# A change to a kernel

A Trainium2 kernel in Tile for eight cores. Each change is traced through the code before it is run; then its result is given, and at the end why.

## The inputs

From the reference program:

~~~python
D_MODEL = 1024
BATCH = 1
SEQ = 1024
DEPTH = 1
D_MIX = D_MODEL
A_HEADS = 8
A_HEAD_DIM = 64
D_A = A_HEADS * A_HEAD_DIM
B_GROUPS = 8
B_GROUP_DIM = 64
D_B = B_GROUPS * B_GROUP_DIM
D_IN = 2 * D_A + D_B
CHUNK = 128
N_EXPERTS = 64
TOP_K = 8
N_EXPERT_GROUPS = 8
TOPK_GROUPS = 4
D_EXPERT = 256
D_SHARED = 256
ROUTED_SCALE = 2.5
EXPERT_BLOCK = 128
EPS = 1e-6
kernel_name = "hybrid_sgu_fnet_moe_encoder"
_drawn_inputs = setup_float32
def setup_float32(seed: int = 0) -> dict:
    key = jax.random.key(0)
    ks = jax.random.split(key, 22)
    f32 = jnp.float32
    L = DEPTH
    def nrm(k, shape, scale):
        return jax.random.normal(k, shape, f32) * scale
    return {
        "x": jax.random.normal(ks[0], (BATCH, SEQ, D_MODEL), f32),
        "norm1_g": 1.0 + nrm(ks[1], (L, D_MODEL), 0.01),
        "w_in": nrm(ks[2], (L, D_MODEL, D_IN), D_MODEL ** -0.5),
        "sgu_ln_g": 1.0 + nrm(ks[3], (L, D_A), 0.01),
        "sgu_ln_b": nrm(ks[4], (L, D_A), 0.02),
        "w_spatial": nrm(ks[5], (L, A_HEADS, CHUNK, CHUNK), CHUNK ** -0.5),
        "b_spatial": 1.0 + nrm(ks[6], (L, A_HEADS, CHUNK), 0.01),
        "out_norm_a_g": 1.0 + nrm(ks[7], (L, D_A), 0.01),
        "out_norm_b_g": 1.0 + nrm(ks[8], (L, D_B), 0.01),
        "w_out": nrm(ks[9], (L, D_MIX, D_MODEL), D_MIX ** -0.5),
        "norm2_g": 1.0 + nrm(ks[10], (L, D_MODEL), 0.01),
        "w_router": nrm(ks[11], (L, D_MODEL, N_EXPERTS), D_MODEL ** -0.5),
        "router_bias": nrm(ks[12], (L, N_EXPERTS), 0.01),
        "w_gate": nrm(ks[13], (L, N_EXPERTS, D_MODEL, D_EXPERT), D_MODEL ** -0.5),
        "w_up": nrm(ks[14], (L, N_EXPERTS, D_MODEL, D_EXPERT), D_MODEL ** -0.5),
        "w_down": nrm(ks[15], (L, N_EXPERTS, D_EXPERT, D_MODEL), D_EXPERT ** -0.5),
        "ws_gate": nrm(ks[16], (L, D_MODEL, D_SHARED), D_MODEL ** -0.5),
        "ws_up": nrm(ks[17], (L, D_MODEL, D_SHARED), D_MODEL ** -0.5),
        "ws_down": nrm(ks[18], (L, D_SHARED, D_MODEL), D_SHARED ** -0.5),
        "final_norm_g": 1.0 + nrm(ks[19], (D_MODEL,), 0.01),
    }
def setup_float32(seed=0):
    import zlib
    import numpy as np
    out = dict(_drawn_inputs(seed))
    spreads = {}
    factors = {}
    for name, (base, spread) in spreads.items():
        noise = np.random.default_rng([zlib.crc32(name.encode()), seed]).standard_normal(out[name].shape)
        drawn = base * np.exp(spread * noise) if base else spread * noise
        out[name] = __import__('jax').numpy.asarray(drawn.astype(out[name].dtype))
    for name, factor in factors.items():
        out[name] = (out[name] * factor).astype(out[name].dtype)
    return out
def setup_inputs():
    return {k: jnp.asarray(v).astype(jnp.bfloat16) for k, v in setup_float32(0).items()}
~~~

## The kernel

This version passes the check below.

~~~python
import ml_dtypes
import numpy as np
from concourse import bass, mybir
from concourse.libnrt import PhysicalAddress, get_dma_mask_from_physical, logical_to_physical_core_id
BF = mybir.dt.bfloat16
F16 = mybir.dt.float16
F32 = mybir.dt.float32
I32 = mybir.dt.int32
U32 = mybir.dt.uint32
OP = mybir.AluOpType
AF = mybir.ActivationFunctionType
AX = mybir.AxisListType
ALL = ("core_a", "core_b", "hbm")
G8 = [list(range(8))]
EPS = 1e-6
CAP = 256
CC = CAP // 16
NB = CAP // 128
def input_shard_spec():
    return {
        "x": (None, ALL, None),
        "w_gate": (None, ALL, None, None),
        "w_up": (None, ALL, None, None),
        "w_down": (None, ALL, None, None),
    }
def _tables():
    bf = ml_dtypes.bfloat16
    k = np.arange(1024)
    ang = 2 * np.pi * ((k[:, None] * k[None, :]) % 1024) / 1024.0
    C, S = np.cos(ang) / 16.0, np.sin(ang) / 16.0
    dft = np.zeros((8, 128, 8, 256), np.float32)
    for c in range(8):
        for t in range(8):
            dft[c, :, t, 0:128] = C[t * 128:(t + 1) * 128, c * 128:(c + 1) * 128]
            dft[c, :, t, 128:256] = S[t * 128:(t + 1) * 128, c * 128:(c + 1) * 128]
    d = np.arange(64)
    a64 = 2 * np.pi * ((d[:, None] * d[None, :]) % 64) / 64.0
    cd = np.kron(np.eye(2), np.cos(a64)) / 16.0
    sd = -np.kron(np.eye(2), np.sin(a64)) / 16.0
    i = np.arange(128)
    ident = np.eye(128)
    upper = (i[:, None] < i[None, :]).astype(np.float32)
    ones = np.ones((128, 128))
    rep = (i[:, None] % 16 == i[None, :] % 16).astype(np.float32)
    cst = np.concatenate([ident, cd, sd, upper, ones, rep], axis=1).astype(np.float16)
    sel = np.zeros((8, 512), np.float32)
    for h in range(8):
        sel[h, h * 64:(h + 1) * 64] = 1
    fc = np.zeros((128, 128), np.float32)
    fc[:, 0:16] = np.arange(16)[None, :]
    tri = (np.arange(8)[None, :] < np.arange(8)[:, None]).astype(np.float32)
    fc[:, 16:80] = tri.reshape(1, 64)
    fc[:, 80:88] = i[:, None] + 128 * np.arange(8)[None, :] + 1
    fc[:, 88:96] = (i[:, None] // 16 == np.arange(8)[None, :])
    fc[:, 96] = 1025 + i
    fc[:, 97] = 1153 + i
    fc[:, 98:114] = np.arange(16)[None, :] - 256
    return dft.astype(np.float16), cst, sel.astype(bf), fc
def kernel(tc, ins, outs):
    nc = tc.nc
    dft_np, cst_np, sel_np, fc_np = _tables()
    dft_d = nc.inline_tensor(dft_np, name="dft_tab")
    cst_d = nc.inline_tensor(cst_np, name="cst_tab")
    sel_d = nc.inline_tensor(sel_np, name="sel_tab")
    fc_d = nc.inline_tensor(fc_np, name="fc_tab")
    part = nc.dram_tensor("part", [1280, 1024], BF)
    dall = nc.dram_tensor("dall", [8, 128, 1024], F16)
    pid = nc.sync.partition_id()
    V, S, T, P, SY = nc.vector, nc.scalar, nc.tensor, nc.gpsimd, nc.sync
    with tc.sbuf_pool(name="sb", bufs=1) as sb, tc.sbuf_pool(name="rot", bufs=2) as rot, \
            tc.psum_pool(name="p1", bufs=4) as p1, tc.psum_pool(name="p2", bufs=2) as p2:
        def b1(shape, dtype=F32, name="b1"):
            return p1.tile(shape, dtype, tag="b1", name=name)
        def b2(shape, dtype=F32, name="b2"):
            return p2.tile(shape, dtype, tag="b2", name=name)
        def st(shape, dtype, name):
            return sb.tile(shape, dtype, name=name)
        ph1 = tc.sbuf_pool(name="ph1", bufs=1)
        ph1p = ph1.__enter__()
        def st1(shape, dtype, name):
            return ph1p.tile(shape, dtype, name=name)
        def load_expert(e, pool, after=None):
            for lst, nm, src, shp in ((wg, "wg", "w_gate", [128, 8, 256]), (wu, "wu", "w_up", [128, 8, 256]),
                                      (wd, "wd", "w_down", [128, 2, 1024])):
                t = pool.tile(shp, BF, name="%s%d" % (nm, e))
                big(t[:], ins[src][0, e].rearrange("(k p) n -> p k n", p=128), after)
                lst.append(t)
        paced = []
        def big(out, in_, after=None):
            d = SY.dma_start(out=out, in_=in_)
            if after is not None:
                tc.add_manual_dep(d.ins, after.ins.name,
                                  mybir.DependencyInfo(mybir.DependencyClass.Sync, mybir.DependencyReason.DATA),
                                  reason="let the exchange go first")
            if len(paced) >= 3:
                tc.add_manual_dep(d.ins, paced[-3].ins.name,
                                  mybir.DependencyInfo(mybir.DependencyClass.Sync, mybir.DependencyReason.DATA),
                                  reason="pace the loads")
            paced.append(d)
        x = st([128, 1024], BF, "x")
        SY.dma_start(out=x[:], in_=ins["x"][0])
        cst = st([128, 768], F16, "cst")
        S.dma_start(out=cst[:], in_=cst_d[:, :])
        vec = st1([24, 128], BF, "vec")
        S.dma_start(out=vec[0:8, :], in_=ins["norm1_g"][0].rearrange("(k p) -> k p", p=128))
        warm = st([128, 1], F32, "warm")
        V.memset(warm[:], 0.25)
        S.activation(warm[:], warm[:], AF.Gelu)
        wtile = st([128, 512], BF, "wtile")
        V.memset(wtile[:], 0.0)
        def warm_pe(n):
            pwm = b1([128, 512])
            for i in range(n):
                T.matmul(pwm[:], lhsT=wtile[:, 0:128], rhs=wtile[:], start=(i == 0), stop=(i == n - 1))
        warm_pe(14)
        win = st1([128, 8, 1536], BF, "win")
        win_v = ins["w_in"][0].rearrange("(k p) n -> p k n", p=128)
        def load_win(c0):
            for k0 in (0, 4):
                big(win[:, k0:k0 + 4, c0:c0 + 512], win_v[:, k0:k0 + 4, c0:c0 + 512])
        load_win(1024)
        SY.dma_start(out=vec[8:16, :], in_=ins["norm2_g"][0].rearrange("(k p) -> k p", p=128))
        SY.dma_start(out=vec[16:20, :], in_=ins["out_norm_a_g"][0].rearrange("(k p) -> k p", p=128))
        SY.dma_start(out=vec[20:24, :], in_=ins["out_norm_b_g"][0].rearrange("(k p) -> k p", p=128))
        load_win(512)
        rows = st1([1, 3072], BF, "rows")
        SY.dma_start(out=rows[:, 2048:2560], in_=ins["sgu_ln_g"][0:1, :])
        SY.dma_start(out=rows[:, 2560:3072], in_=ins["sgu_ln_b"][0:1, :])
        wsp = st1([128, 8, 128], BF, "wsp")
        SY.dma_start(out=wsp[:], in_=ins["w_spatial"][0].rearrange("h p q -> p h q"))
        sel = st1([8, 512], BF, "sel")
        SY.dma_start(out=sel[:], in_=sel_d[:, :])
        bsp = st1([8, 128], BF, "bsp")
        SY.dma_start(out=bsp[:], in_=ins["b_spatial"][0])
        dft = st1([128, 8, 256], F16, "dft")
        big(dft[:], dft_d[bass.ds(pid, 1)].rearrange("o p t f -> (o p) t f"))
        big(win[:, 0:4, 0:512], win_v[:, 0:4, 0:512])
        wout = st1([128, 8, 1024], BF, "wout")
        wr = st([128, 8, 64], BF, "wr")
        rb = st([128, 64], BF, "rb")
        fc = st([128, 128], F32, "fc")
        wsgu = st([128, 8, 512], BF, "wsgu")
        wsd = st([128, 2, 1024], BF, "wsd")
        wg, wu, wd = [], [], []
        def load_rest(after):
            big(win[:, 4:8, 0:512], win_v[:, 4:8, 0:512], after)
            SY.dma_start(out=rows[:, 0:1024], in_=ins["norm2_g"][0:1, :])
            SY.dma_start(out=rows[:, 1024:2048], in_=ins["final_norm_g"][:].unsqueeze(0))
            wout_v = ins["w_out"][0].rearrange("(k p) n -> p k n", p=128)
            for k0 in (0, 2, 4, 6):
                big(wout[:, k0:k0 + 2, :], wout_v[:, k0:k0 + 2, :])
            SY.dma_start(out=wr[:], in_=ins["w_router"][0].rearrange("(k p) n -> p k n", p=128))
            SY.dma_start(out=rb[:], in_=ins["router_bias"][0].partition_broadcast(128))
            SY.dma_start(out=fc[:], in_=fc_d[:, :])
            big(wsgu[:, :, 0:256], ins["ws_gate"][0].rearrange("(k p) n -> p k n", p=128))
            big(wsgu[:, :, 256:512], ins["ws_up"][0].rearrange("(k p) n -> p k n", p=128))
            big(wsd[:], ins["ws_down"][0].rearrange("(k p) n -> p k n", p=128))
            for e in range(3):
                load_expert(e, sb)
        zero = st([128, 1024], BF, "zero")
        P.memset(zero[:], 0.0)
        ident = cst[:, 0:128]
        cdm, sdm = cst[:, 128:256], cst[:, 256:384]
        upper, ones, repm = cst[:, 384:512], cst[:, 512:640], cst[:, 640:768]
        identf = st([128, 128], F32, "identf")
        P.tensor_copy(identf[:], ident)
        wrf = st([128, 8, 64], F32, "wrf")
        identb = st([128, 128], BF, "identb")
        V.tensor_copy(identb[:], ident)
        pv = b1([128, 8], BF)
        T.transpose(pv[:], vec[0:8, :], identb[0:8, 0:8])
        gcol = st([128, 24], F32, "gcol")
        g1t = st([128, 8], F32, "g1t")
        V.tensor_copy(g1t[:], pv[:])
        g1c, g2c, gac, gbc = g1t[:], gcol[:, 8:16], gcol[:, 16:20], gcol[:, 20:24]
        mhalf_t = st([128, 1], F32, "mhalf")
        P.memset(mhalf_t[:], -0.5)
        mhalf = mhalf_t[:]
        def rstd_of(ss, n, name):
            r = st([128, 1], F32, name)
            V.tensor_scalar(r[:], ss, 1.0 / n, EPS, OP.mult, OP.add)
            P.tensor_tensor(r[:], r[:], mhalf, OP.pow)
            return r
        junk = st([128, 1024], BF, "junk")
        ss1 = st([128, 1], F32, "ss1")
        S.activation(junk[:], x[:], AF.Square, accum_out=ss1[:])
        r1 = rstd_of(ss1[:], 1024, "r1")
        xs = st1([128, 1024], F16, "xs")
        S.activation(xs[:, 0:512], x[:, 0:512], AF.Copy, scale=r1[:])
        V.tensor_scalar(xs[:, 512:1024], x[:, 512:1024], r1[:], None, OP.mult)
        px = b1([128, 8, 128], F16)
        for k in range(8):
            T.transpose(px[:, k, :], xs[:, k * 128:(k + 1) * 128], ident)
        xT = st1([128, 8, 128], F16, "xT")
        for k0 in (0, 4):
            V.tensor_tensor(xT[:, k0:k0 + 4, :], px[:, k0:k0 + 4, :],
                            g1c[:, k0:k0 + 4].unsqueeze(2).to_broadcast([128, 4, 128]), OP.mult)
        def proj(c0):
            ps = b1([128, 512])
            for k in range(8):
                T.matmul(ps[:], lhsT=xT[:, k, :], rhs=win[:, k, c0:c0 + 512], start=(k == 0), stop=(k == 7))
            return ps
        pz = proj(1024)
        zb = st1([128, 512], F16, "zb")
        S.copy(zb[:, 0:256], pz[:, 0:256])
        zcopy = V.tensor_copy(zb[:, 256:512], pz[:, 256:512])
        load_rest(zcopy)
        zall = st1([128, 8, 512], F16, "zall")
        with tc.collective(replica_groups=G8, shared_outs=[zall[:]], sems=1) as cc:
            (rs,) = cc.sems
            n = cc.remote_dma_broadcast_einops(zall[:], zb[:], remote_sem=rs, repeat="R p f -> S p R f")
            cc.wait_inc(rs, n, acquire=[zall[:]])
        g2r = st([128, 1024], BF, "g2r")
        fg = st([128, 1024], BF, "fg")
        lng = st1([128, 512], BF, "lng")
        lnb = st1([128, 512], BF, "lnb")
        oner = st1([1, 128], BF, "oner")
        V.memset(oner[:], 1.0)
        def row_bcast(i):
            dst = (lng[:], lnb[:], g2r[:, 0:512], g2r[:, 512:1024], fg[:, 0:512], fg[:, 512:1024])[i]
            c0 = (2048, 2560, 0, 512, 1024, 1536)[i]
            pr0 = b1([128, 512])
            T.matmul(pr0[:], lhsT=oner[:], rhs=rows[:, c0:c0 + 512], start=True, stop=True)
            S.copy(dst, pr0[:])
        row_bcast(0)
        row_bcast(1)
        pvv = proj(512)
        v = st1([128, 512], F32, "v")
        S.activation(v[:], pvv[:], AF.Gelu)
        wst = st1([128, 8, 128], BF, "wst")
        pw = b1([128, 8, 128], BF)
        for h_ in range(8):
            T.transpose(pw[:, h_, :], wsp[:, h_, :], identb[:])
        V.tensor_copy(wst[:], pw[:])
        pv2 = b1([128, 24], BF)
        T.transpose(pv2[:], vec[:], identb[0:24, 0:24])
        V.tensor_copy(gcol[:], pv2[:])
        bst = st([128, 6], F32, "bst")
        V.bn_stats(bst[:], v[:])
        mv = st([128, 2], F32, "mv")
        V.bn_aggr(mv[:], bst[:])
        rv = st([128, 1], F32, "rv")
        V.tensor_scalar(rv[:], mv[:, 1:2], EPS, None, OP.add)
        P.tensor_tensor(rv[:], rv[:], mhalf, OP.pow)
        vn = st1([128, 512], F32, "vn")
        V.scalar_tensor_tensor(vn[:], v[:], mv[:, 0:1], lng[:], OP.subtract, OP.mult)
        vl = st1([128, 512], F16, "vl")
        V.scalar_tensor_tensor(vl[:], vn[:], rv[:], lnb[:], OP.mult, OP.add)
        pu = proj(0)
        u = st1([128, 512], F16, "u")
        S.activation(u[:], pu[:], AF.Gelu)
        pm = b1([128, 512])
        T.matmul(pm[:], lhsT=bsp[:], rhs=sel[:], start=True, stop=False)
        for h_ in range(8):
            T.matmul(pm[:, h_ * 64:(h_ + 1) * 64], lhsT=wst[:, h_, :], rhs=vl[:, h_ * 64:(h_ + 1) * 64],
                     start=False, stop=(h_ == 7))
        ab = st1([128, 4, 256], F16, "ab")
        for j2 in range(2):
            pab = b1([128, 2, 256])
            for jj in range(2):
                j = j2 * 2 + jj
                for t in range(8):
                    T.matmul(pab[:, jj, :], lhsT=zall[:, t, j * 128:(j + 1) * 128], rhs=dft[:, t, :],
                             start=(t == 0), stop=(t == 7))
            if j2 == 0:
                V.tensor_copy(ab[:, 0:2, :], pab[:])
            else:
                S.copy(ab[:, 2:4, :], pab[:])
        ya = st1([128, 512], F16, "ya")
        V.tensor_tensor(ya[:], pm[:], u[:], OP.mult)
        pya = b1([128, 4, 128], F16)
        for j in range(4):
            T.transpose(pya[:, j, :], ya[:, j * 128:(j + 1) * 128], ident)
        yaT = st1([128, 4, 128], F16, "yaT")
        V.tensor_tensor(yaT[:], pya[:], gac.unsqueeze(2).to_broadcast([128, 4, 128]), OP.mult)
        pyb = b1([128, 4, 128])
        T.matmul(pyb[:], lhsT=cdm, rhs=ab[:, :, 0:128], start=True, stop=False)
        T.matmul(pyb[:], lhsT=sdm, rhs=ab[:, :, 128:256], start=False, stop=True)
        ybT = st1([128, 4, 128], F16, "ybT")
        V.tensor_tensor(ybT[:], pyb[:], gbc.unsqueeze(2).to_broadcast([128, 4, 128]), OP.mult)
        sqb = st1([128, 4, 128], BF, "sqb")
        S.activation(sqb[:], pyb[:], AF.Square)
        ssa = st([128, 1], F32, "ssa")
        S.activation(junk[:, 0:512], ya[:], AF.Square, accum_out=ssa[:])
        ra = rstd_of(ssa[:], 512, "ra")
        h = st([128, 1024], F32, "h")
        po = b2([128, 1024])
        for hf in range(2):
            for j in range(4):
                T.matmul(po[:, hf * 512:(hf + 1) * 512], lhsT=yaT[:, j, :],
                         rhs=wout[:, j, hf * 512:(hf + 1) * 512], start=(j == 0), stop=(j == 3))
            sl = slice(hf * 512, (hf + 1) * 512)
            V.scalar_tensor_tensor(h[:, sl], po[:, sl], ra[:], x[:, sl], OP.mult, OP.add)
        pss = b1([128, 1])
        for j in range(4):
            T.matmul(pss[:], lhsT=sqb[:, j, :], rhs=ones[:, 0:1], start=(j == 0), stop=(j == 3))
        rbn = rstd_of(pss[:], 512, "rbn")
        po2 = b2([128, 1024])
        for hf in range(2):
            for j in range(4):
                T.matmul(po2[:, hf * 512:(hf + 1) * 512], lhsT=ybT[:, j, :],
                         rhs=wout[:, 4 + j, hf * 512:(hf + 1) * 512], start=(j == 0), stop=(j == 3))
        ss2 = st([128, 2], F32, "ss2")
        for hf in range(2):
            sl = slice(hf * 512, (hf + 1) * 512)
            V.scalar_tensor_tensor(h[:, sl], po2[:, sl], rbn[:], h[:, sl], OP.mult, OP.add)
            S.activation(junk[:, sl], h[:, sl], AF.Square, accum_out=ss2[:, hf:hf + 1])
        for i in range(2, 6):
            row_bcast(i)
        P.tensor_copy(wrf[:], wr[:])
        ss2t = st([128, 1], F32, "ss2t")
        V.tensor_tensor(ss2t[:], ss2[:, 0:1], ss2[:, 1:2], OP.add)
        r2 = rstd_of(ss2t[:], 1024, "r2")
        ph1.__exit__(None, None, None)
        ph3 = tc.sbuf_pool(name="ph3", bufs=1)
        fall = ph3.__enter__().tile([128, 8, 1024], BF, name="fall")
        ph2 = tc.sbuf_pool(name="ph2", bufs=1)
        ph2p = ph2.__enter__()
        hn16 = st([128, 1024], F16, "hn16")
        for hf in range(2):
            sl = slice(hf * 512, (hf + 1) * 512)
            V.scalar_tensor_tensor(hn16[:, sl], h[:, sl], r2[:], g2r[:, sl], OP.mult, OP.mult)
        gall = st([128, 8, 8], F32, "gall")
        cc_cm = tc.collective(replica_groups=G8, shared_outs=[dall[:], gall[:]], sems=2)
        cc = cc_cm.__enter__()
        s0, s1 = cc.sems
        n0 = cc.remote_dma_broadcast_einops(dall[:].rearrange("r p f -> p r f"), hn16[:],
                                            remote_sem=s0, repeat="R p f -> S p R f")
        hnf = st([128, 8, 128], F32, "hnf")
        hnT = st([128, 8, 128], BF, "hnT")
        for hf in range(2):
            ph = b1([128, 4, 128])
            for j in range(4):
                k = hf * 4 + j
                T.transpose(ph[:, j, :], h[:, k * 128:(k + 1) * 128], identf[:])
            V.tensor_tensor(hnf[:, hf * 4:hf * 4 + 4, :], ph[:],
                            g2c[:, hf * 4:hf * 4 + 4].unsqueeze(2).to_broadcast([128, 4, 128]), OP.mult)
            P.tensor_copy(hnT[:, hf * 4:hf * 4 + 4, :], hnf[:, hf * 4:hf * 4 + 4, :])
        plg = b1([128, 64])
        for k in range(8):
            T.matmul(plg[:], lhsT=hnf[:, k, :], rhs=wrf[:, k, :], start=(k == 0), stop=(k == 7))
        sc = st([128, 8, 8], F32, "sc")
        S.activation(sc[:].rearrange("p g e -> p (g e)"), plg[:], AF.Sigmoid, scale=r2[:])
        bi = st([128, 8, 8], F32, "bi")
        V.tensor_tensor(bi[:].rearrange("p g e -> p (g e)"), sc[:].rearrange("p g e -> p (g e)"), rb[:], OP.add)
        m8 = st([128, 8, 8], F32, "m8")
        for g in range(8):
            V.max(m8[:, g, :], bi[:, g, :])
        gs = st([128, 8], F32, "gs")
        V.tensor_tensor(gs[:], m8[:, :, 0], m8[:, :, 1], OP.add)
        t4 = st([128, 8], F32, "t4")
        V.max(t4[:], gs[:])
        V.memset(t4[:, 4:8], 3e38)
        rg = st([128, 8], F32, "rg")
        V.match_replace(rg[:], t4[:], gs[:], -3e38)
        V.tensor_scalar(rg[:], rg[:], -2e38, -1e30, OP.is_ge, OP.mult)
        mk = st([128, 8, 8], F32, "mk")
        V.tensor_tensor(mk[:], bi[:], rg[:].unsqueeze(2).to_broadcast([128, 8, 8]), OP.add)
        t8 = st([128, 8], F32, "t8")
        V.max(t8[:], mk[:])
        rep = st([128, 8, 8], F32, "rep")
        V.match_replace(rep[:], t8[:], mk[:], -3e38)
        wt = st([128, 64], F32, "wt")
        wsum = st([128, 1], F32, "wsum")
        V.scalar_tensor_tensor(wt[:], rep[:].rearrange("p g e -> p (g e)"), -2e38,
                               sc[:].rearrange("p g e -> p (g e)"), OP.is_lt, OP.mult, accum_out=wsum[:])
        V.reciprocal(wsum[:], wsum[:])
        gates = st([128, 64], F32, "gates")
        gates_i = V.tensor_scalar(gates[:], wt[:], wsum[:], 2.5, OP.mult, OP.mult)
        n1 = cc.remote_dma_broadcast_einops(gall[:], gates[:], remote_sem=s1,
                                            rearrange="R p (S e) -> S p R e")
        cc.wait_inc(s0, n0, acquire=[dall[:]])
        cc.wait_inc(s1, n1, acquire=[gall[:]])
        cc_cm.__exit__(None, None, None)
        part_v = part[:, :].rearrange("(t p) f -> p t f", p=128)
        for t0 in (0, 2, 4, 6, 8):
            big(part_v[:, t0:t0 + 2, :], zero[:].unsqueeze(1).to_broadcast([128, 2, 1024]), gates_i)
        pg = b1([128, 512])
        for k in range(8):
            T.matmul(pg[:], lhsT=hnT[:, k, :], rhs=wsgu[:, k, :], start=(k == 0), stop=(k == 7))
        sg = st([128, 256], F32, "sg")
        S.activation(sg[:], pg[:, 0:256], AF.Silu, scale=r2[:])
        sh = st([128, 256], BF, "sh")
        V.scalar_tensor_tensor(sh[:], pg[:, 256:512], r2[:], sg[:], OP.mult, OP.mult)
        psh = b1([128, 2, 128], BF)
        for f in range(2):
            T.transpose(psh[:, f, :], sh[:, f * 128:(f + 1) * 128], identb[:])
        shT = st([128, 2, 128], BF, "shT")
        V.tensor_copy(shT[:], psh[:])
        psd = b2([128, 1024])
        for hf in range(2):
            for f in range(2):
                T.matmul(psd[:, hf * 512:(hf + 1) * 512], lhsT=shT[:, f, :],
                         rhs=wsd[:, f, hf * 512:(hf + 1) * 512], start=(f == 0), stop=(f == 1))
        msk = st([128, 8, 8], BF, "msk")
        V.tensor_scalar(msk[:], gall[:], 0.0, None, OP.is_gt)
        ppos = b1([128, 8, 8])
        T.matmul(ppos[:], lhsT=upper, rhs=msk[:], start=True, stop=False)
        for t in range(7):
            T.matmul(ppos[:, t + 1:8, :], lhsT=ones,
                     rhs=msk[:, t, :].unsqueeze(1).to_broadcast([128, 7 - t, 8]),
                     start=False, stop=(t == 6))
        posi = st([128, 8, 8], I32, "posi")
        V.scalar_tensor_tensor(posi[:], msk[:], -4096.0, ppos[:], OP.mult, OP.add)
        pr = st([128, 8, 8], I32, "pr")
        pq = st([128, 8, 8], I32, "pq")
        V.tensor_scalar(pq[:], posi[:], 4, None, OP.arith_shift_right)
        V.tensor_scalar(pr[:], posi[:], 15, None, OP.bitwise_and)
        oa = st([128, 8, 8, 16], F16, "oa")
        oq = st([128, 8, 8, CC], F16, "oq")
        ob = st([128, 8, 8, 2, CC], F16, "ob")
        io = fc[:, 0:16]
        io2 = fc[:, 98:114]
        for t0 in (0, 4):
            ts = slice(t0, t0 + 4)
            bc = [128, 4, 8, 16]
            V.tensor_tensor(oq[:, ts, :, :], pq[:, ts, :].unsqueeze(3).to_broadcast(bc),
                            io2.unsqueeze(1).unsqueeze(1).to_broadcast(bc), OP.is_equal)
            P.tensor_tensor(ob[:, ts, :, 1, :], oq[:, ts, :, :],
                            gall[:, ts, :].unsqueeze(3).to_broadcast(bc), OP.mult)
            V.tensor_tensor(oa[:, ts, :, :], pr[:, ts, :].unsqueeze(3).to_broadcast(bc),
                            io.unsqueeze(1).unsqueeze(1).to_broadcast(bc), OP.is_equal)
            for t in range(t0, t0 + 4):
                S.activation(ob[:, t, :, 0, :], oq[:, t, :, :], AF.Copy, scale=fc[:, 80 + t:81 + t])
        dm = fc[:, 88:96]
        px0 = b1([128, 8, 2 * CC])
        for t in range(8):
            T.matmul(px0[:], lhsT=oa[:, t, :, :].rearrange("p e r -> p (e r)"),
                     rhs=ob[:, t, :, :, :].rearrange("p e a c -> p (e a c)"), start=(t == 0), stop=(t == 7))
        xm = st([128, 8, 2 * CC], F16, "xm")
        V.tensor_tensor(xm[:], px0[:], dm.unsqueeze(2).to_broadcast([128, 8, 2 * CC]), OP.mult)
        pidx = b1([128, 8, 2, CC])
        T.matmul(pidx[:], lhsT=repm, rhs=xm[:], start=True, stop=True)
        gsl = st([128, 8, NB], F32, "gsl")
        vsl = st([128, 8, NB], F32, "vsl")
        sidx = st([128, 8, NB], U32, "sidx")
        tmp = st([128, 8, NB, 2, 8], F32, "tmp")
        for b in range(NB):
            V.tensor_tensor(tmp[:, :, b, :, :], pidx[:, :, :, b * 8:(b + 1) * 8],
                            dm.unsqueeze(1).unsqueeze(1).to_broadcast([128, 8, 2, 8]), OP.mult)
        V.tensor_reduce(vsl[:], tmp[:, :, :, 0, :], AX.X, OP.add)
        V.tensor_reduce(gsl[:], tmp[:, :, :, 1, :], AX.X, OP.add)
        gidx = st([128, 8, NB], U32, "gidx")
        gidx_i = V.tensor_scalar(gidx[:], vsl[:], -1.0, 0.0, OP.add, OP.max)
        emp = st([128, 8, NB], F32, "emp")
        for b in range(NB):
            V.tensor_scalar(emp[:, :, b], vsl[:, :, b], 0.0, fc[:, 96 + b:97 + b], OP.is_equal, OP.mult)
        V.scalar_tensor_tensor(sidx[:], vsl[:], -1.0, emp[:], OP.add, OP.add)
        drows = dall[:].rearrange("r p f -> (r p) f")
        xrs, xgs, hTs, prev, last_g = {}, {}, {}, {}, []
        def gather(e):
            for b in range(NB):
                xr = rot.tile([128, 1024], F16, name="xr", bufs=4)
                last_g.append(P.indirect_dma_start(
                    out=xr[:], out_offset=None, in_=drows,
                    in_offset=bass.IndirectOffsetOnAxis(ap=gidx[:, e, b:b + 1], axis=0)))
                xrs[e, b] = xr
        def turn(e):
            xg = rot.tile([128, 8, CAP], F16, name="xg")
            for b in range(NB):
                xr = xrs.pop((e, b))
                pt = b1([128, 8, 128], F16)
                for k in range(8):
                    T.transpose(pt[:, k, :], xr[:, k * 128:(k + 1) * 128], ident)
                (V.tensor_copy if b == 0 else S.copy)(xg[:, :, b * 128:(b + 1) * 128], pt[:])
            xgs[e] = xg
        def gate_up(e):
            xg = xgs.pop(e)
            hT = rot.tile([128, 2, CAP], BF, name="hT")
            for f in range(2):
                pgu = b1([128, 2, CAP])
                for i, w in enumerate((wg, wu)):
                    for k in range(8):
                        T.matmul(pgu[:, i, :], lhsT=w[e][:, k, f * 128:(f + 1) * 128], rhs=xg[:, k, :],
                                 start=(k == 0), stop=(k == 7))
                sgt = rot.tile([128, CAP], F32, name="sgt")
                S.activation(sgt[:], pgu[:, 0, :], AF.Silu)
                V.tensor_tensor(hT[:, f, :], sgt[:], pgu[:, 1, :], OP.mult)
            hTs[e] = hT
        def down(e):
            hT = hTs.pop(e)
            for b in range(NB):
                pd = b2([128, 1024])
                for hf in range(2):
                    for f in range(2):
                        T.matmul(pd[:, hf * 512:(hf + 1) * 512], lhsT=hT[:, f, b * 128:(b + 1) * 128],
                                 rhs=wd[e][:, f, hf * 512:(hf + 1) * 512], start=(f == 0), stop=(f == 1))
                y = rot.tile([128, 1024], BF, name="y", bufs=4)
                S.activation(y[:, 0:512], pd[:, 0:512], AF.Copy, scale=gsl[:, e, b:b + 1])
                V.tensor_scalar(y[:, 512:1024], pd[:, 512:1024], gsl[:, e, b:b + 1], None, OP.mult)
                sca = P.indirect_dma_start(out=part[:, :],
                                           out_offset=bass.IndirectOffsetOnAxis(ap=sidx[:, e, b:b + 1], axis=0),
                                           in_=y[:], in_offset=None, compute_op=OP.add)
                if b:
                    tc.declare_no_dep(sca.ins, prev[e, 0], reason="rows of one expert are distinct tokens")
                prev[e, b] = sca.ins
        gather(0)
        gather(1)
        for e in range(3, 8):
            load_expert(e, ph2p, after=last_g[0])
        turn(0)
        for e in range(9):
            if e + 2 < 8:
                gather(e + 2)
            if e + 1 < 8:
                turn(e + 1)
            if e < 8:
                gate_up(e)
            if e == 0:
                V.tensor_tensor(h[:], psd[:], h[:], OP.add)
                for i in range(8):
                    P.memset(fall[:, i, :], 0.0)
            if e:
                down(e - 1)
        ph2.__exit__(None, None, None)
        tail = tc.sbuf_pool(name="tail", bufs=1)
        tailp = tail.__enter__()
        rcv = [tailp.tile([128, 8, 512], BF, name="rcv%d" % hf) for hf in range(2)]
        part_s = part[0:1024, :].rearrange("(s p) f -> p s f", p=128)
        with tc.collective(replica_groups=G8, shared_outs=[rcv[0][:], rcv[1][:]], sems=2) as cc:
            for hf in range(2):
                n = cc.remote_dma_broadcast_einops(rcv[hf][:], part_s[:, :, hf * 512:(hf + 1) * 512],
                                                   remote_sem=cc.sems[hf], rearrange="R p S f -> S p R f")
            for hf in range(2):
                cc.wait_inc(cc.sems[hf], n, acquire=[rcv[hf][:]])
        pc = b2([128, 1024])
        ssf = st([128, 2], F32, "ssf")
        for i in range(36):
            T.matmul(pc[:, 0:512], lhsT=wtile[:, 0:128], rhs=wtile[:], start=(i == 0), stop=(i == 35))
        for hf in range(2):
            sl = slice(hf * 512, (hf + 1) * 512)
            for r in range(8):
                T.matmul(pc[:, sl], lhsT=ident, rhs=rcv[hf][:, r, :], start=(r == 0), stop=(r == 7))
            V.tensor_tensor(h[:, sl], pc[:, sl], h[:, sl], OP.add)
            S.activation(junk[:, sl], h[:, sl], AF.Square, accum_out=ssf[:, hf:hf + 1])
        sst = st([128, 1], F32, "sst")
        V.tensor_tensor(sst[:], ssf[:, 0:1], ssf[:, 1:2], OP.add)
        rf = rstd_of(sst[:], 1024, "rf")
        fin = st([128, 1024], BF, "fin")
        V.scalar_tensor_tensor(fin[:], h[:], rf[:], fg[:], OP.mult, OP.mult)
        with tc.collective(replica_groups=G8, shared_outs=[fall[:]], sems=1) as cc:
            (rs,) = cc.sems
            for arm in tc.SwitchCoreId([mybir.EngineType.Pool], n=128):
                r = arm.logical % 8
                base = arm.logical - r
                phys = [logical_to_physical_core_id(base + q, arm.node_id_4) for q in range(8)]
                mask = [get_dma_mask_from_physical(p_, phys[0]) for p_ in phys]
                dst = PhysicalAddress.from_phys(phys[0], node_id=arm.node_id_4)
                cc.remote_dma(fall[:, r, :], fin[:], remote_sem=rs, pid=dst.pnc,
                              routing_id=dst.rid, dma_engine_mask=mask[r])
                if r == 0:
                    cc.wait_inc(rs, sum(bin(m).count("1") for m in mask), acquire=[fall[:]])
        SY.dma_start(out=outs[0][0].rearrange("(r p) f -> p r f", p=128), in_=fall[:])
        tail.__exit__(None, None, None)
        ph3.__exit__(None, None, None)
~~~

## The check

Each version is built for the chip and then run in the instruction-level simulator with its race detector on. The run must end, and the outputs must be finite and agree with the reference within bounds. A version can fail by a data race, a semaphore race, a deadlock, NaN or inf, wrong values, a read of memory that it has not written, or a refusal by the build. The simulator fills memory that was never written with NaN and refuses most reads of bytes that still belong to an earlier tile. Tile gives a tile its slot at its first write; tiles of one tag take their slots in the order in which the code first writes them, while other ready work may be reordered; a deadlock over slots is found when the kernel is built. The race detector takes semaphore waits and drains, with what follows from them, as order. Queue order serves between TensorE's matmuls and transposes, except in the row-tile case below; on another engine it does not order a compute instruction's write after an earlier compute instruction's read, whatever the distance. It also counts as data races, when nothing orders them, two engines on one PSUM bank and 32-partition quadrant, reads included; two matmuls from different row tiles of one tiling mode into one bank and quadrant; and two Pool instructions in which different Q7 cores both read or both write the same 16 partitions, the cores being counted from each operand's start partition. A wait on an engine's compute instruction covers its earlier compute instructions. Most reads of SBUF or PSUM bytes last written under another tensor's name are refused, padding included.

## Change 1, to the kernel above

~~~diff
--- before.py
+++ after.py
@@ -400,6 +400,11 @@
             T.matmul(ppos[:, t + 1:8, :], lhsT=ones,
                      rhs=msk[:, t, :].unsqueeze(1).to_broadcast([128, 7 - t, 8]),
                      start=False, stop=(t == 6))
+        pcnt = b1([1, 8])
+        for t in range(8):
+            T.matmul(pcnt[:], lhsT=ones[:, 0:1], rhs=msk[:, t, :], start=(t == 0), stop=(t == 7))
+        cnt = st([1, 8], I32, "cnt")
+        V.tensor_scalar(cnt[:], pcnt[:], 1.0, float(CAP), OP.max, OP.min)
         posi = st([128, 8, 8], I32, "posi")
         V.scalar_tensor_tensor(posi[:], msk[:], -4096.0, ppos[:], OP.mult, OP.add)
         pr = st([128, 8, 8], I32, "pr")
@@ -456,7 +461,7 @@
                     in_offset=bass.IndirectOffsetOnAxis(ap=gidx[:, e, b:b + 1], axis=0)))
                 xrs[e, b] = xr
         def turn(e):
-            xg = rot.tile([128, 8, CAP], F16, name="xg")
+            xg = rot.tile([128, 8, CAP], BF, name="xg")
             for b in range(NB):
                 xr = xrs.pop((e, b))
                 pt = b1([128, 8, 128], F16)
@@ -471,7 +476,9 @@
                 pgu = b1([128, 2, CAP])
                 for i, w in enumerate((wg, wu)):
                     for k in range(8):
-                        T.matmul(pgu[:, i, :], lhsT=w[e][:, k, f * 128:(f + 1) * 128], rhs=xg[:, k, :],
+                        T.matmul(pgu[:, i, :].shape_from_register(T.shape_register(e)),
+                                 lhsT=w[e][:, k, f * 128:(f + 1) * 128],
+                                 rhs=xg[:, k, :].shape_from_register(T.shape_register(e)),
                                  start=(k == 0), stop=(k == 7))
                 sgt = rot.tile([128, CAP], F32, name="sgt")
                 S.activation(sgt[:], pgu[:, 0, :], AF.Silu)
@@ -494,6 +501,11 @@
                 if b:
                     tc.declare_no_dep(sca.ins, prev[e, 0], reason="rows of one expert are distinct tokens")
                 prev[e, b] = sca.ins
+        _, counts = nc.values_load_multi_w_load_instructions(
+            cnt[0:1, :], engines=[mybir.EngineType.PE], min_val=1, max_val=CAP,
+            skip_runtime_bounds_check_because="clamped to 1..CAP when written")
+        for e in range(8):
+            T.move_shape([T.shape_register(e)], [((1, counts[e]),)])
         gather(0)
         gather(1)
         for e in range(3, 8):
~~~

### Trace

1. Hunks in order.
- Hunk one adds `pcnt = b1([1, 8])` (tag "b1", 4 PSUM slots), eight matmuls into it, and SBUF `cnt` [1, 8] I32, written by VectorE.
- Hunk two changes `xg` from F16 to BF, with the same byte size and the same tag "xg".
- Hunk three wraps the gate/up output `pgu[:, i, :]` and the moving operand `xg[:, k, :]` in `shape_from_register(T.shape_register(e))`.
- Hunk four loads `cnt` into eight PE values and fills eight shape registers with `((1, counts[e]),)`.

2. Hunk one, values. `lhsT=ones[:, 0:1]` is [128, 1] F16 and `rhs=msk[:, t, :]` is [128, 8] BF.
- The output is partition 0, 8 fp32 columns. Trip t=0 starts with `start=True`, t=3 accumulates, and t=7 stops.
- `pcnt[0, e]` is therefore the number of tokens in all 1024 whose gate for local expert e is above zero. Every addend is 0 or 1, so fp32 is exact.
- Could the new group clear the open bits of `ppos`? `ppos` and `pcnt` are both live, and two live tiles do not share a slot, so they hold different banks. The `ppos` group is also already stopped at t=6. Nothing is lost.

3. Hunk one, slots. Is there a slot cycle? First writes in code order are `ppos`, then `pcnt`, then later `px0`.
- `ppos` is released after `posi`, and `pcnt` after the `V.tensor_scalar(cnt[:], ...)`.
- Neither reader waits on a later b1 tile, and four slots exist. No cycle arises.

4. `V.tensor_scalar(cnt[:], pcnt[:], 1.0, float(CAP), OP.max, OP.min)` has one PSUM input and an SBUF output, which VectorE may do. The result is an integer in 1..256 converted to I32. All of `cnt[0:1, :]` is written before the load that names it.

5. Hunk two. `pt` stays F16, and `V.tensor_copy` or `S.copy` casts it into BF `xg`.
- The read of PSUM may have any dtype, and the output is SBUF.
- The tile is 8*256*2 = 4096 bytes per partition, as before, and both halves b=0 and b=1 fill columns 0..127 and 128..255. So `xg` is fully written before gate/up.
- The bf16 rounding of the normalised tokens adds an error of about 2^-9 relative per element, the same scale as the bf16 weights. Routing uses `hnf`, not `xg`, so the selection cannot flip.

6. Hunk four, order. The load reads `cnt` on PE, and `move_shape` for e=0..7 follows it in program order before `gather(0)` and every `gate_up`. Whether the builder ties a matmul to the `move_shape` it depends on, and how many shape registers PE has, is in code that is left out. No verdict is built on that here.

7. Hunk three, intended shape. `pgu = b1([128, 2, CAP])` is 2*256*4 = 2048 bytes per partition, one full bank.
- The static operand `pgu[:, 0, :]` is [128, 256]. With the register, the free dimension becomes step 1, count `counts[e]`.
- If an expert had 130 tokens, the gate group would write columns 0..129 and the up group columns 256..385.
- Are the dropped columns the empty ones? Slots are assigned by `ppos`, a running count from 0, so tokens of expert e fill slots 0..counts[e]-1. The computed part is the right part.

8. `start=(k == 0)` for i=0 clears written-bits over the whole 2 KiB bank on four quadrants, but not the data. Trips k=1..6 add and k=7 ends. Then i=1, k=0 clears the bits again. The gate group is complete, so nothing is summed into it afterwards. The PSUM page of the Trainium skill says bytes that the matmul does not write keep their old data.

9. Who writes the remaining columns? The reader is unchanged: `S.activation(sgt[:], pgu[:, 0, :], AF.Silu)` takes all 256 columns, and `V.tensor_tensor(hT[:, f, :], sgt[:], pgu[:, 1, :], OP.mult)` takes columns 256..511. No memset of `pgu` is printed, and the matmuls are its only writers. For a count of 130, columns 130..255 and 386..511 are read without a write by this tile.

10. Could every count be 256, so that the gap is empty? 1024 tokens with `TOP_K` 8 give 8192 assignments over 64 experts, an average of 128. Counts of 256 everywhere would need 16384. At least one expert, on some core, has at most 128, leaving at least 128 columns per half unwritten. The gap is certain.

11. What lies in the gap? By trip e=0 the order of first writes in tag "b1" is: `pt` for turn(0) b=0 and b=1, `pt` for turn(1) b=0 and b=1, then `pgu` f=0 and f=1.
- Each `pt` [128, 8, 128] F16 is 8*128*2 = 2048 bytes, so it fills its bank.
- The four slots have been used many times already (`px0`, `pidx`, and the projections before them), so `pgu` takes a bank last written under another tile's name.
- Columns past the count still belong to that earlier tile. A middle trip, e=4, is the same with `pt` of turn(5) or an earlier `pgu`. So is the last, e=7, where the earlier tiles are `pt` or `pgu` of e=6.

12. Does harmlessness downstream excuse the read? The empty slots have `gsl` 0 and `sidx` pointing at rows 1024 and up, while `part_s` reads rows 0..1023. Stale values would thus never reach the output as numbers. The check, however, refuses the read itself at `S.activation`, before any such masking.

13. `down` and the scatter are otherwise unchanged. The `hT` columns past the count come only from the faulty read, so they add nothing earlier.

14. Weighing. The count path, slots and dtype close. The stale tail of `pgu` is met on every schedule, at the first `gate_up` whose count is below 256. Possible trouble with the register-shape calls at build cannot be judged from the printed lines and ranks below it. The forecast is that the simulator will refuse the Silu read of `pgu` as bytes of an earlier tile.

Verdict before the run: it reads memory that it has not written, or goes out of bounds (chance of passing: 8 in 100).

### Result

The version read memory that it had not written, or went out of bounds.

~~~text
concourse.bass_interp.WorkerFailure: Worker process crashed during simulation: 1 (exit code 1), 2 (exit code 1), 3 (exit code 1), 4 (exit code 1), 5 (exit code 1), 6 (exit code 1), 7 (exit code 1), 8 (exit code 1)
Worker 1 raised RuntimeError: Attempt to read data for psum tensor b1_740 (id: 37) accessed memory that's potentially conflicting with
- b1_690 (line 73, id: 33)
(The other workers' errors are in this exception's `raised`, and on stderr.)
~~~

## Trying a fix

Steps 9 and 11 found it. Counting PSUM tiles from one, id 37 is likely `pgu` f=0 of e=0, and id 33, four b1 tiles earlier, `pt` of turn(0) b=0. Columns past the count need a write under `pgu`'s own name, since Silu, `hT` and down span all CAP.

~~~diff
--- before.py
+++ after.py
@@ -475,4 +475,5 @@
             for f in range(2):
                 pgu = b1([128, 2, CAP])
+                V.memset(pgu[:], 0.0)
                 for i, w in enumerate((wg, wu)):
                     for k in range(8):
~~~

The VectorE memset writes all 2048 bytes per partition before the matmuls. Each `start` clears only bits, so skipped columns stay zero and `hT` is zero there. The tile keeps its order in the tag, since the memset stands where its first matmul stood, and no slot cycle arises, since earlier `pt` readers do not wait on it. The remaining risks are dependency tracking through the register shapes, a wrong runtime count, and the bf16 rounding of `xg`, none of which the first run got far enough to clear. Chance of passing: 80 in 100.

The patched version passed the check.

The pass confirms that zeroing `pgu` closes the refused read, and that the register shapes, the counts and the BF `xg` hold within the bounds. It was not run on a chip. The memset cures the fault: gap columns of `pgu`, and so of `hT`, are defined zeros. The output by the code did not need those zeros, so for the output the memset only satisfies the check. Each `pgu`'s matmuls now wait for a VectorE write that also covers columns they then overwrite. Shortening the readers by the count is another place to mend, but the columns past the count would still need a write, since the `down` matmuls read all columns of `hT`.

## Why change 1 failed

The deciding rule is the check's: most reads of bytes last written under another tensor's name are refused, the Silu read here among them, whatever becomes of the values later. Before the change the full-width matmuls wrote both halves of `pgu` under its own name, so the full-width readers were covered.

By the code only the checker objects (not run on a chip). A gap column of `hT` affects only its own slot's row, scattered to 1024 or above, since `sidx` becomes -1 plus 1025 or 1153 plus the partition. `part_s` reads rows 0 to 1023.

The trace in hindsight. The forecast was right. Steps 9 and 11 decided it, and step 10's counts hold: 8192 assignments, 16384 needed, average 128. Step 6 left open the register and `move_shape` calls, which rest on left-out lines; the first run shows that the build accepted them and reached a read, and the patched version passed with them. Step 7's reading of the register as a column count was an assumption that both runs support. Step 11's choices for e=4 and e=7 stay open. Step 12's harmless tail agrees with `sidx` and `part_s`, and the refusal came all the same.

To carry over. When a matmul's output is shortened by a runtime count, check that every reader of that PSUM tile is shortened by the same count or that the rest is written under the same tile, even where the extra columns are discarded later.
